# A change to a kernel

A Trainium2 kernel in Tile for eight cores. Each change is traced through the code before it is run; then its result is given, and at the end why.

## The inputs

From the reference program:

~~~python
D_MODEL = 1024
BATCH = 1
SEQ = 512
DEPTH = 1
GRID_W = 64
CTX_LEN = 256
N_HEADS = 4
D_KEY = D_MODEL // 2
D_VAL = D_MODEL
HEAD_K = D_KEY // N_HEADS
HEAD_V = D_VAL // N_HEADS
DECAY_RANK = 16
DECAY_TAU = 16.0
CHUNK = 64
D_CONV = D_MODEL
CONV_W = 3
D_FF = ((-(-8 * D_MODEL // 3)) + 255) // 256 * 256
EPS = 1e-6
IN_SPLITS = (D_KEY, D_KEY, D_VAL, D_VAL, 2 * DECAY_RANK, D_CONV, D_CONV, D_CONV, D_MODEL, D_MODEL)
N_IN = sum(IN_SPLITS)
kernel_name = "hybrid_gla_shortconv_dit_block"
_drawn_inputs = setup_float32
def setup_float32(seed: int = 0) -> dict:
    key = jax.random.key(0)
    ks = jax.random.split(key, 20)
    nrm = lambda k, shape, s: jax.random.normal(k, shape, jnp.float32) * s
    return {
        "x": nrm(ks[0], (BATCH, SEQ, D_MODEL), 1.0),
        "c": nrm(ks[1], (BATCH, D_MODEL), 1.0),
        "ctx": nrm(ks[2], (BATCH, CTX_LEN, D_MODEL), 1.0),
        "c_ctx": nrm(ks[3], (D_MODEL,), 1.0),
        "w_ada": nrm(ks[4], (DEPTH, D_MODEL, 6 * D_MODEL), 0.5 * D_MODEL ** -0.5),
        "b_ada": nrm(ks[5], (DEPTH, 6 * D_MODEL), 0.01),
        "g_mix": 1.0 + nrm(ks[6], (DEPTH, D_MODEL), 0.02),
        "w_in": nrm(ks[7], (DEPTH, D_MODEL, N_IN), D_MODEL ** -0.5),
        "w_dec_up": nrm(ks[8], (DEPTH, 2, DECAY_RANK, D_KEY), DECAY_RANK ** -0.5),
        "b_dec": nrm(ks[9], (DEPTH, 2, D_KEY), 0.1),
        "g_head": 1.0 + nrm(ks[10], (DEPTH, HEAD_V), 0.02),
        "w_gla_out": nrm(ks[11], (DEPTH, D_VAL, D_MODEL), D_VAL ** -0.5),
        "w_conv": nrm(ks[12], (DEPTH, CONV_W, D_CONV), CONV_W ** -0.5),
        "w_conv_out": nrm(ks[13], (DEPTH, D_CONV, D_MODEL), D_CONV ** -0.5),
        "w_mix_out": nrm(ks[14], (DEPTH, D_MODEL, D_MODEL), D_MODEL ** -0.5),
        "g_ffn": 1.0 + nrm(ks[15], (DEPTH, D_MODEL), 0.02),
        "w_ffn_in": nrm(ks[16], (DEPTH, D_MODEL, 2 * D_FF), D_MODEL ** -0.5),
        "w_ffn_out": nrm(ks[17], (DEPTH, D_FF, D_MODEL), D_FF ** -0.5),
        "g_final": 1.0 + nrm(ks[18], (D_MODEL,), 0.02),
    }
def setup_float32(seed=0):
    import zlib
    import numpy as np
    out = dict(_drawn_inputs(seed))
    spreads = {}
    factors = {'ctx': 14.554,
     'c_ctx': 22.611,
     'b_ada': 4.45,
     'g_mix': 6.622,
     'w_dec_up': 3.214,
     'b_dec': 64.0,
     'g_head': 176.717,
     'g_ffn': 64.0,
     'g_final': 23.818}
    for name, (base, spread) in spreads.items():
        noise = np.random.default_rng([zlib.crc32(name.encode()), seed]).standard_normal(out[name].shape)
        drawn = base * np.exp(spread * noise) if base else spread * noise
        out[name] = __import__('jax').numpy.asarray(drawn.astype(out[name].dtype))
    for name, factor in factors.items():
        out[name] = (out[name] * factor).astype(out[name].dtype)
    return out
def setup_inputs():
    return {k: jnp.asarray(v).astype(jnp.bfloat16) for k, v in setup_float32(0).items()}
~~~

## The kernel

This version passes the check below. Lines that stand in the diff are not repeated here, as marked.

~~~python
from contextlib import ExitStack
from concourse import mybir
import concourse.bass as bass
ACT = mybir.ActivationFunctionType
ALU = mybir.AluOpType
ENG = mybir.EngineType
BF = mybir.dt.bfloat16
F32 = mybir.dt.float32
U16 = mybir.dt.uint16
EPS = 1e-6
CORES = ("core_a", "core_b", "hbm")
HEAD = ("core_a", "core_b")
def input_shard_spec():
    return {
        "w_dec_up": (None, None, None, HEAD),
        "b_dec": (None, None, HEAD),
        "g_head": (None, "hbm"),
        "w_conv": (None, None, CORES),
        "w_gla_out": (None, None, CORES),
        "w_conv_out": (None, None, CORES),
        "w_mix_out": (None, None, CORES),
        "w_ffn_out": (None, CORES, None),
        "g_final": (("core_b", "hbm"),),
    }
def kernel(tc, ins, outs):
    nc = tc.nc
    out = outs[0]
    V, A, P, TE, SP = nc.vector, nc.scalar, nc.gpsimd, nc.tensor, nc.sync
    pid = SP.partition_id()
    pid_v = V.partition_id()
    with ExitStack() as es:
        sb = es.enter_context(tc.sbuf_pool(name="sb", bufs=1))
        ps = es.enter_context(tc.psum_pool(name="ps", bufs=1))
        TAGS = {"ot": "xs", "w1s": "xn", "pt": "hT", "on0": "wada1", "on1": "xc",
                "fa00": "ek0", "fa01": "eq0", "fa02": "ek1", "fa10": "eq1", "fa11": "wc", "fa12": "ekk1",
                "ccs": "ek0", "t1": "eq0", "u": "ek1", "uc": "eq1", "tga": "ekk1", "tgb": "ekk2", "gs": "sp",
                "chs": "wc", "u0": "wc", "rB0": "Sall0", "rB1": "Sall1"}
        def T(name, shape, dt=BF):
            return sb.tile(shape, dt, name=name, tag=TAGS.get(name, name))
        def PSUM(tag, n):
            def mk(name, shape=(128, 512), dt=F32):
                return ps.tile(list(shape), dt, name=name, tag=tag, bufs=n)
            return mk
        PA, PB, PC = PSUM("A", 4), PSUM("B", 2), PSUM("C", 2)
        mod1g = T("mod1g", [128, 8, 4], F32)
        mod2g = T("mod2g", [128, 8, 4], F32)
        convg = T("convg", [128, 8, 512])
        ogg = [T(f"ogg{i}", [128, 8, 256]) for i in range(2)]
        ssg = [T(f"ssg{i}", [128, 8, 2], F32) for i in range(2)]
        mgg = [T(f"mgg{i}", [128, 8, 256]) for i in range(2)]
        x1g = [T(f"x1g{i}", [128, 8, 256]) for i in range(2)]
        s1g = [T(f"s1g{i}", [128, 8, 2], F32) for i in range(2)]
        fssg = [T(f"fssg{i}", [128, 8, 1], F32) for i in range(2)]
        pg, fing = ogg, mgg
        shared = [mod1g, mod2g, convg, *ogg, *ssg, *mgg, *x1g, *s1g, *fssg]
        cc = es.enter_context(
            tc.collective(replica_groups=[list(range(8))], shared_outs=[t[:] for t in shared], sems=len(shared) + 4)
        )
        sems = iter(cc.sems)
        es.enter_context(tc.manual_schedule(engines={ENG.PE, ENG.Activation, ENG.DVE, ENG.Pool, ENG.SP}))
        def gather(dst, src, pat="R p f -> S p R f", kind="repeat"):
            sem = next(sems)
            inc = cc.remote_dma_broadcast_einops(dst[:], src, remote_sem=sem, **{kind: pat})
            cc.wait_inc(sem, inc, acquire=[dst[:]])
        def ld(t, ap, eng=SP):
            eng.dma_start(out=t, in_=ap)
        nhalf = T("nhalf", [128, 8], F32)
        P.memset(nhalf[:], -0.5)
        def rpow(o, i, eps, n):
            t = T("rp_" + str(len(rp_n)), [128, 8], F32)
            rp_n.append(0)
            P.tensor_scalar(t[:, 0:n], i, eps, None, ALU.add)
            P.tensor_tensor(o, t[:, 0:n], nhalf[:, 0:n], ALU.pow)
        rp_n = []
        par1 = T("par1", [16, 128])
        par2 = T("par2", [128, 128])
        wada1 = T("wada1", [128, 8, 256])
        xs = T("xs", [128, 4, 1024])
# ... lines 79 to 89 stand in the diff
        ld(par2[0:8, :], ins["g_mix"][0, :].rearrange("(k p) -> k p", p=128), A)
        ld(par2[8:56, :], ins["b_ada"][0, :].rearrange("(k p) -> k p", p=128), A)
        ident = T("ident", [128, 128])
        ones = T("ones", [128, 128])
        masks = T("masks", [128, 2, 64])
        inc = [T(f"inc{d}", [128, 2, 64]) for d in range(2)]
        Md = [T(f"Md{d}", [128, 2, 64]) for d in range(2)]
        Mu = [T(f"Mu{d}", [128, 128]) for d in range(2)]
        V.memset(ident[:], 0.0)
        V.memset(wup32[:], 0.0)
        V.memset(ones[:], 1.0)
        V.memset(masks[:], 1.0)
        for d in range(2):
            V.memset(inc[d][:], 0.0)
            for hf in range(2):
                V.memset(inc[d][64 * hf:64 * hf + 64, hf, :], 1.0)
            V.memset(Mu[d][:], 1.0)
        P.affine_select(out=ident[:], in_=ident[:], pattern=[[-1, 128]], compare_op=ALU.not_equal,
                        fill=1.0, base=0, channel_multiplier=1)
        for d in range(2):
            pt_, cm_ = (1, -1) if d == 0 else (-1, 1)
            for hf in range(2):
                sl = slice(64 * hf, 64 * hf + 64)
                P.affine_select(out=inc[d][sl, hf, :], in_=inc[d][sl, hf, :], pattern=[[pt_, 64]],
                                compare_op=ALU.is_ge, fill=0.0, base=0, channel_multiplier=cm_)
                P.affine_select(out=masks[sl, d, :], in_=masks[sl, d, :], pattern=[[pt_, 64]],
                                compare_op=ALU.is_ge, fill=0.0, base=0, channel_multiplier=cm_)
            P.affine_select(out=Mu[d][:], in_=Mu[d][:], pattern=[[-pt_, 128]], compare_op=ALU.is_gt, fill=0.0,
                            base=0, channel_multiplier=-cm_)
        rep = T("rep", [32, 4, 32])
        V.tensor_copy(rep[:], ident[0:32, 0:32].unsqueeze(1).to_broadcast([32, 4, 32]))
        for d in range(2):
            V.tensor_copy(Md[d][:], inc[d][:])
            for hf in range(2):
                sub = slice(64 * hf + 32 * d, 64 * hf + 32 * d + 32)
                V.tensor_scalar(Md[d][sub, hf, :], Md[d][sub, hf, :], -1.0, None, ALU.add)
                V.memset(Md[d][sub, hf, 31 + d:32 + d], 1.0)
        for d in range(2):
            ld(wup32[16 * d:16 * d + 16, 128 * d:128 * d + 128], ins["w_dec_up"][0, d, :, :])
        ld(par2[56:64, :], ins["g_ffn"][0, :].rearrange("(k p) -> k p", p=128))
        ld(par2[64:65, :], ins["g_head"][:, :])
        ld(par2[65:68, :], ins["w_conv"][0, :, :])
        ld(bd[:], ins["b_dec"][:, :, :].rearrange("o d k -> o (d k)"))
        cp = PC("cp", [128, 16], BF)
        TE.transpose(cp[:], par1[:], ident[0:16, 0:16])
        cth = T("cth", [128, 16], F32)
        cs = T("cs", [128, 2, 8])
# ... lines 137 to 143 stand in the diff
                TE.matmul(m1p[:, t, :], lhsT=wada1[:, k, t * 128:(t + 1) * 128], rhs=cs[:, :, k], start=(k == 0), stop=(k == 7))
# ... lines 145 to 150 stand in the diff
        ld(w_dd[:], w_in[0, :, 3072:3104].rearrange("(k p) n -> p k n", p=128))
        def win(t, start, n=128):
            ld(t, w_in[0, :, bass.ds(start, n)].rearrange("(k p) n -> p k n", p=128))
            return t
        hd = (pid // 2) * 128
        w_kv = T("w_kv", [128, 8, 256])
        win(w_kv[:, :, 0:128], hd + 512)
        w_q = T("w_q", [128, 8, 128])
        win(w_q[:], hd)
        win(w_kv[:, :, 128:256], pid * 128 + 1024)
        ws = {}
        for name, c0 in (("g", 2048), ("cc", 4128), ("ch", 5152), ("cb", 3104), ("ga", 6176), ("gb", 7200)):
            ws[name] = T("w_" + name, [128, 8, 128])
            win(ws[name][:], pid * 128 + c0)
            if name == "cb":
                wada2 = T("wada2", [128, 8, 512])
                ld(wada2[:], ins["w_ada"][0, :, bass.ds(pid * 512 + 2048, 512)].rearrange("(k p) n -> p k n", p=128))
        xown = T("xown", [128, 4, 128])
        ld(xown[:], ins["x"][0, :, bass.ds(pid * 128, 128)].rearrange("(t p) n -> p t n", p=128))
        wo = {}
        for name in ("w_conv_out", "w_gla_out", "w_mix_out"):
            wo[name] = T("s_" + name, [128, 8, 128])
            ld(wo[name][:], ins[name][0, :, :].rearrange("(k p) n -> p k n", p=128))
        w1 = T("w1", [128, 8, 2, 352])
        for half in range(2):
            ld(w1[:, :, half, :], ins["w_ffn_in"][0, :, bass.ds(pid * 352 + 2816 * half, 352)].rearrange("(k p) n -> p k n", p=128))
        w2 = T("w2", [128, 3, 1024])
        ld(w2[:, 0:2, :], ins["w_ffn_out"][0, 0:256, :].rearrange("(k p) n -> p k n", p=128))
# ... lines 179 to 233 stand in the diff
        V.tensor_tensor(Am[:], m1v[:, 8:16, :], b1p[:].unsqueeze(2).to_broadcast([128, 8, 2]), ALU.add)
        V.tensor_tensor(Am[:], Am[:], col("gmix", 0, 8).unsqueeze(2).to_broadcast([128, 8, 2]), ALU.mult)
        V.tensor_tensor(Bm[:], m1v[:, 0:8, :], col("bada", 0, 8).unsqueeze(2).to_broadcast([128, 8, 2]), ALU.add)
        hT = T("hT", [128, 8, 512])
# ... lines 238 to 244 stand in the diff
        def proj(pt, w, rhs, ks=range(8)):
            for k in ks:
# ... lines 247 to 253 stand in the diff
        bdr = bd[:].unsqueeze(1).to_broadcast([1, 2, 256])
        def zp_mm(j, mk):
            zp = mk(f"zp{j}", [128, 2, 256])
            TE.matmul(zp[:], lhsT=ones[0:1, :], rhs=bdr, start=True, stop=False)
            for t in range(2):
                tok = (2 * j + t) * 128
                TE.matmul(zp[:, t, :], lhsT=dds[:, tok:tok + 128], rhs=wup[:], start=False, stop=(t == 1))
            A.activation(sp[:, 2 * j:2 * j + 2, :, :].rearrange("p t d k -> p (t d k)"), zp[:].rearrange("p t n -> p (t n)"),
                         ACT.Softplus, scale=-1.0)
        I16 = 1.0 / 16.0
# ... lines 264 to 297 stand in the diff
        ctp = PC("ctp", [128, 2, 2, 128])
        for d in range(2):
            for t in range(2):
                more = t == d
                TE.matmul(ctp[:, d, t, :], lhsT=sp[:, t, d, :], rhs=Mu[d][:], start=True, stop=not more)
                if more:
                    TE.matmul(ctp[:, d, t, :], lhsT=sp[:, 1 - t, d, :], rhs=ones[:], start=False, stop=True)
        ek = [T(f"ek{d}", [128, 512], F32) for d in range(2)]
        eq = [T(f"eq{d}", [128, 512], F32) for d in range(2)]
        emid = [T(f"emid{d}", [128, 8], F32) for d in range(2)]
        edec = [T(f"edec{d}", [128, 8], F32) for d in range(2)]
        ke = [T(f"ke{d}", [128, 8, 64]) for d in range(2)]
        kk = [T(f"kk{d}", [128, 8, 64]) for d in range(2)]
        qe = [T(f"qe{d}", [128, 8, 64]) for d in range(2)]
        qi = [T(f"qi{d}", [128, 8, 64]) for d in range(2)]
        wc = T("wc", [128, 2, 256], F32)
        kkc = T("kkc", [128, 2, 256])
        vs = T("vs", [128, 6, 128])
        sT = T("sT", [128, 2, 4, 128])
        P.memset(sT[:], 0.0)
        kkT = T("kkT", [128, 2, 6, 128])
        def flat(t):
            return t[:].rearrange("p n c -> p (n c)")
        def v_proj(p, h, n):
# ... lines 322 to 331 stand in the diff
        vcp = kvc[:, 256:512].rearrange("p (t n) -> p t n", t=2)
        v_proj(vcp, hc, 2)
        lo, hi = slice(0, 32), slice(32, 64)
        scp = []
        for d in range(2):
            eqv = eq[d][:].rearrange("p (n c) -> p n c", c=64)
            ekv = ek[d][:].rearrange("p (n c) -> p n c", c=64)
            mc, oc = (31, 63) if d == 0 else (32, 0)
            A.activation(eq[d][:], flat(dfp[d]), ACT.Exp, scale=-I16)
            A.activation(ek[d][:], flat(dfp[d]), ACT.Exp, scale=I16)
            V.tensor_copy(emid[d][:], eqv[:, :, mc])
            V.tensor_tensor(edec[d][:], eqv[:, :, mc], eqv[:, :, oc], ALU.mult)
            V.memset(eqv[:, :, mc:mc + 1], 1.0)
# ... lines 345 to 354 stand in the diff
            P.tensor_tensor(qi[d][:], qe[d][:], emid[d][:].unsqueeze(2).to_broadcast([128, 8, 64]), ALU.mult)
        for d in range(2):
            sc = PC(f"scp{d}", [128, 4, 2, 64])
            qa, qb = (hi, lo) if d == 0 else (lo, hi)
            o0 = 32 * d
            for pr in range(4):
                TE.matmul(sc[:, pr, :, qa], lhsT=ke[d][:, 2 * pr:2 * pr + 2, :].rearrange("p a b -> p (a b)"), rhs=qe[d][:, 2 * pr:2 * pr + 2, qa],
                          start=True, stop=True)
                for hf in range(2):
                    n, b = 2 * pr + hf, 64 * hf
# ... lines 365 to 371 stand in the diff
                TE.transpose(kt[:, 2 + t, :], kk[d][:, 2 * t:2 * t + 2, :].rearrange("p n c -> p (n c)"), ident[:])
            if d == 0:
                A.copy(kkT[:, d, :, :], kt[:])
# ... lines 375 to 386 stand in the diff
        for d in range(2):
# ... lines 388 to 401 stand in the diff
        proj(chp, ws["ch"], hT)
        def state(step):
            for d in range(2):
                n = step if d == 0 else 7 - step
                V.scalar_tensor_tensor(Sall[d][:, step + 1, :], Sall[d][:, step, :], edec[d][:, n:n + 1], kvt[(d, step)], ALU.mult, ALU.add)
        def select(d):
            qa, qb = (hi, lo) if d == 0 else (lo, hi)
            o0 = 32 * d
            for hf in range(2):
                b = 64 * hf
                for rows, q in ((slice(b, b + 64), qa), (slice(b + o0, b + o0 + 32), qb)):
                    nr = rows.stop - rows.start
                    V.copy_predicated(sT[rows, d, :, b + q.start:b + q.stop], masks[rows, d, q].unsqueeze(1).to_broadcast([nr, 4, 32]).bitcast(U16),
                                      scp[d][rows, :, hf, q])
        select(0)
        select(1)
        for step in range(4):
            state(step)
        for d in range(2):
            A.copy(Sb[d][:, 0:4, :], Sall[d][:, 0:4, :])
        for step in range(4, 7):
            state(step)
        A.activation(sg[:], gp[:], ACT.Silu)
        for d in range(2):
            A.copy(Sb[d][:, 4:8, :], Sall[d][:, 4:8, :])
        gh16 = T("gh16", [128, 1], F32)
        V.tensor_scalar(gh16[:], col("ghead"), 16.0, None, ALU.mult)
# ... lines 429 to 434 stand in the diff
            for j in range(2):
                pr = 2 * h2 + j
                for d in range(2):
                    TE.matmul(op[:, 2 * j:2 * j + 2, :], lhsT=vs[:, 2 + pr, :], rhs=sT[:, d, pr, :], start=(j == 0 and d == 0), stop=False)
            for n in range(4 * h2, 4 * h2 + 4):
                i = n - 4 * h2
                for d in range(2):
                    TE.matmul(op[:, i, :], lhsT=Sb[d][:, n if d == 0 else 7 - n, :], rhs=qi[d][:, n, :], start=False, stop=(i == 3 and d == 1))
            opf = flat(op)
            osq = T(f"osq{h2}", [128, 256])
            A.activation(osq[:], opf, ACT.Square)
            V.scalar_tensor_tensor(og[h2][:], opf, gh16[:], sg[:, h2 * 256:(h2 + 1) * 256], ALU.mult, ALU.mult)
            gather(ogg[h2], og[h2][:])
            ssp = PB(f"ssp{h2}", [128, 2])
            for t in range(2):
                TE.matmul(ssp[:, t:t + 1], lhsT=osq[:, t * 128:(t + 1) * 128], rhs=ones[:, 0:1], start=True, stop=True)
# ... lines 451 to 485 stand in the diff
        rhs_ = {}
        def rpre(i):
            hs = T(f"hs{i}", [128, 4, 2], F32)
            rh = T(f"rh{i}", [128, 4, 2])
            sv = ssg[i][:].rearrange("p (h v) t -> p h v t", v=2)
            V.tensor_tensor(hs[:], sv[:, :, 0, :], sv[:, :, 1, :], ALU.add)
            for hh in range(2):
                hv = slice(2 * hh, 2 * hh + 2)
                P.tensor_tensor(rh[:, hv, :], hs[:, hv, :], nhalf[:, 0:4].rearrange("p (a b) -> p a b", a=2), ALU.pow)
            rhs_[i] = rh
        def rnorm(i):
            rh = rhs_[i]
            rB = T(f"rB{i}", [128, 4, 256])
            on = T(f"on{i}", [128, 8, 256])
            for hh in range(2):
                rp = PB(f"rp{i}{hh}", [128, 2, 2, 128])
                for j in range(2):
                    for t in range(2):
                        TE.matmul(rp[:, j, t, :], lhsT=rh[:, 2 * hh + j, t:t + 1].to_broadcast([128, 128]), rhs=ident[:], start=True, stop=True)
                A.copy(rB[:, 2 * hh:2 * hh + 2, :], rp[:].rearrange("p j t n -> p j (t n)"))
                for h in range(2 * hh, 2 * hh + 2):
                    V.tensor_tensor(on[:, 2 * h:2 * h + 2, :], ogg[i][:, 2 * h:2 * h + 2, :],
                                    rB[:, h, :].unsqueeze(1).to_broadcast([128, 2, 256]), ALU.mult)
            return on
        def gla_out(i, on):
            sl = slice(256 * i, 256 * i + 256)
            ygp = PA(f"ygp{i}", [128, 256])
            proj(ygp, wo["w_gla_out"], on)
            mg = T(f"mg{i}", [128, 256], F32)
            V.scalar_tensor_tensor(mg[:], tg["ga"][:, sl], 1.0, ygp[:], ALU.add, ALU.mult)
            V.tensor_tensor(mgb[i][:], mg[:], t1[:, sl], ALU.add)
            gather(mgg[i], mgb[i][:])
        MT = [(0, 128), (128, 256), (256, 352)]
        w1s = T("w1s", [128, 8, 2, 352])
        gs = T("gs", [128, 2, 512])
        def scale_w1(ks):
            for k in ks:
                V.tensor_scalar(w1s[:, k, :, :], w1[:, k, :, :], A2[:, k:k + 1], None, ALU.mult)
        def scale_w2(ms):
# ... lines 525 to 534 stand in the diff
        gla_out(0, on0)
        on1 = rnorm(1)
        gla_out(1, on1)
        m2 = T("m2", [128, 32], F32)
        V.tensor_tensor(m2[:], mod2g[:].rearrange("p r t -> p (r t)"), col("bada", 16, 32), ALU.add)
        gt1 = T("gt1", [128, 1], F32)
        V.tensor_scalar(gt1[:], m2[:, bass.ds(pid_v, 1)], 0.5, None, ALU.mult)
        sh2b = T("sh2b", [128, 8])
        V.tensor_copy(sh2b[:], m2[:, 8:16])
        gt2b = T("gt2b", [128, 8])
# ... lines 545 to 556 stand in the diff
            mxp = PA(f"mxp{i}", [128, 256])
            proj(mxp, wo["w_mix_out"], mgg[i])
            x1 = T(f"x1_{i}", [128, 256])
            V.scalar_tensor_tensor(x1[:], mxp[:], gt1[:], xoT[:, sl], ALU.mult, ALU.add)
            gather(x1g[i], x1[:])
            xq = T(f"xq{i}", [128, 256])
            A.activation(xq[:], x1[:], ACT.Square)
            s1p = PC(f"s1p{i}", [128, 2])
            for t in range(2):
                TE.matmul(s1p[:, t:t + 1], lhsT=xq[:, t * 128:(t + 1) * 128], rhs=ones[:, 0:1], start=True, stop=True)
# ... lines 567 to 584 stand in the diff
            s1 = T(f"s1_{i}", [128, 2], F32)
            V.tensor_reduce(s1[:], s1g[i][:].rearrange("p r t -> p t r"), axis=mybir.AxisListType.X, op=ALU.add)
            rr = T(f"rr{i}", [128, 2], F32)
            P.tensor_tensor(rr[:], s1[:], nhalf[:, 0:2], ALU.pow)
            r1p = PC(f"r1p{i}", [128, 2, 128])
            for t in range(2):
                TE.matmul(r1p[:, t, :], lhsT=rr[:, t:t + 1].to_broadcast([128, 128]), rhs=identf[:], start=True, stop=True)
            r1 = T(f"r1_{i}", [128, 256], F32)
            A.copy(r1[:], flat(r1p))
            r1s[i] = r1
            x1o[i] = T(f"x1o{i}", [128, 2, 128])
            V.tensor_copy(x1o[i][:], x1g[i][:, bass.ds((pid_v % 4) * 2, 2), bass.ds((pid_v // 4) * 128, 128)])
        def ffn1(i, m):
            sl = slice(256 * i, 256 * i + 256)
            a, b = MT[m]
            n = b - a
            fp = PA(f"fp{i}{m}", [128, 2, 256])
            for half in range(2):
                for k in range(8):
                    TE.matmul(fp[0:n, half, :], lhsT=w1s[:, k, half, a:b], rhs=x1g[i][:, k, :], start=(k == 0), stop=(k == 7))
            if m == 0 and i == 0:
                ffn_norm(0)
                ffn_norm(1)
            fa = T(f"fa{i}{m}", [128, 2, 256], F32)
            V.tensor_tensor(fa[0:n], fp[0:n], r1s[i][0:n, :].unsqueeze(1).to_broadcast([n, 2, 256]), ALU.mult)
            fs = T(f"fs{i}{m}", [128, 256])
            A.activation(fs[0:n], fa[0:n, 0, :], ACT.Silu, bias=bf[0:n, 0, m:m + 1])
            V.scalar_tensor_tensor(f[0:n, m, sl], fa[0:n, 1, :], bf[0:n, 1, m:m + 1], fs[0:n], ALU.add, ALU.mult)
        pt = T("pt", [128, 2, 8, 256])
        def ffn2(i):
            for t in range(2):
                tok = 256 * i + 128 * t
                for ch in range(2):
                    pp2 = PA(f"pp{i}{t}{ch}")
                    for m, (a, b) in enumerate(MT):
                        n = b - a
                        TE.matmul(pp2[:], lhsT=f[0:n, m, tok:tok + 128], rhs=w2[0:n, m, ch * 512:(ch + 1) * 512], start=(m == 0), stop=(m == 2))
                    dst = pt[:, i, 4 * t + 2 * ch:4 * t + 2 * ch + 2, :].rearrange("p a b -> p (a b)")
                    if ch == 0:
                        A.copy(dst, pp2[:])
                    else:
                        V.tensor_copy(dst, pp2[:])
            gather(pg[i], pt[:, i, :, :], pat="R p S f -> S p R f", kind="rearrange")
        def total(i):
            xf = PB(f"xf{i}", [128, 256])
            for j in range(2):
                TE.matmul(xf[:, j * 128:(j + 1) * 128], lhsT=x1o[i][:, j, :], rhs=ident[:], start=(j == 0), stop=False)
            for s in range(8):
# ... lines 633 to 642 stand in the diff
            V.tensor_reduce(fs2[:], fssg[i][:].rearrange("p (t c) o -> p t (c o)", c=4), axis=mybir.AxisListType.X, op=ALU.add)
            rf = T(f"rf{i}", [128, 2], F32)
            rpow(rf[:], fs2[:], 1024.0 * EPS, 2)
# ... lines 646 to 655 stand in the diff
        ffn1(1, 2)
        total(0)
        ffn2(1)
        final(0)
        total(1)
        final(1)
~~~

## The check

Each version is built for the chip and then run in the instruction-level simulator with its race detector on. The run must end, and the outputs must be finite and agree with the reference within bounds. A version can fail by a data race, a semaphore race, a deadlock, NaN or inf, wrong values, a read of memory that it has not written, or a refusal by the build. The simulator fills memory that was never written with NaN and refuses most reads of bytes that still belong to an earlier tile. Tile gives a tile its slot at its first write; tiles of one tag take their slots in the order in which the code first writes them, while other ready work may be reordered; a deadlock over slots is found when the kernel is built.

## Change 1, to the kernel above

~~~diff
--- before.py
+++ after.py
@@ -79,11 +79,11 @@
         xc = T("xc", [128, 2, 1024])
         wup32 = T("wup32", [32, 256])
         bd = T("bd", [1, 256])
-        ld(wada1[:], ins["w_ada"][0, :, bass.ds(pid * 256, 256)].rearrange("(k p) n -> p k n", p=128))
         ld(par1[0:8, :], ins["c"][0, :].rearrange("(k p) -> k p", p=128), A)
         ld(par1[8:16, :], ins["c_ctx"][:].rearrange("(k p) -> k p", p=128), A)
         for tt in range(4):
             ld(xs[:, tt, :], ins["x"][0, tt * 128:(tt + 1) * 128, :])
+        ld(wada1[:], ins["w_ada"][0, :, bass.ds(pid * 256, 256)].rearrange("(k p) n -> p k n", p=128))
         ld(xc[:], ins["ctx"][0, :, :].rearrange("(t p) n -> p t n", p=128))
         PROW = {"gmix": 0, "bada": 8, "gffn": 56, "ghead": 64, "wconv": 65}
         NPAR = 68
@@ -137,7 +137,51 @@
         A.activation(cth[:], cp[:], ACT.Tanh, scale=0.5)
         V.scalar_tensor_tensor(cs[:].rearrange("p a b -> p (a b)"), cth[:], 1.0, cp[:], ALU.add, ALU.mult)
         warm = T("warm", [128, 1], F32)
-        A.activation(warm[:], ones[:, 0:1], ACT.Softplus)
+        junk = T("junk", [128, 256])
+        ssx = T("ssx", [128, 6], F32)
+        rx = T("rx", [128, 6], F32)
+        xn = T("xn", [128, 6, 1024])
+        xtp = [PA(f"xtp{j}", [128, 2, 512], BF) for j in range(4)]
+        xcp = []
+        def srct(i):
+            return xs[:, i, :] if i < 4 else xc[:, i - 4, :]
+        def stat(i):
+            if i in (0, 1, 3, 5):
+                A.activation(xn[:, i, :], srct(i), ACT.Square, accum_out=ssx[:, i:i + 1])
+            else:
+                V.scalar_tensor_tensor(xn[:, i, :], srct(i), 1.0, srct(i), ALU.mult, ALU.mult, accum_out=ssx[:, i:i + 1])
+            rpow(rx[:, i:i + 1], ssx[:, i:i + 1], 1024.0 * EPS, 1)
+        def norm(i):
+            V.tensor_scalar(xn[:, i, :], srct(i), rx[:, i:i + 1], 32.0, ALU.mult, ALU.mult)
+        def trans(i):
+            for k in range(8):
+                dst = xtp[k // 2][:, k % 2, i * 128:(i + 1) * 128] if i < 4 else xcp[k // 4][:, k % 4, (i - 4) * 128:(i - 3) * 128]
+                TE.transpose(dst, xn[:, i, k * 128:(k + 1) * 128], ident[:])
+        def heat(n):
+            hp = PC("heat")
+            for _ in range(n):
+                TE.matmul(hp[:], lhsT=ident[:], rhs=xs[:, 0, 0:512], start=True, stop=True)
+        wupp = PC("wupp", [128, 256])
+        TE.matmul(wupp[:], lhsT=rep[:].rearrange("p a b -> p (a b)"), rhs=wup32[:], start=True, stop=True)
+        wup = T("wup", [128, 256])
+        pp = PC("pp", [128, 128], BF)
+        TE.transpose(pp[:, 0:NPAR], par2[0:NPAR, :], ident[0:NPAR, 0:NPAR])
+        pcol = T("pcol", [128, NPAR], F32)
+        def col(name, i=0, n=1):
+            return pcol[:, PROW[name] + i:PROW[name] + i + n]
+        stat(0)
+        stat(1)
+        stat(2)
+        norm(0)
+        trans(0)
+        norm(1)
+        trans(1)
+        stat(3)
+        A.copy(pcol[:], pp[:, 0:NPAR])
+        A.copy(wup[:], wupp[:])
+        norm(2)
+        trans(2)
+        norm(3)
         m1p = PC("m1p", [128, 2, 2])
         for t in range(2):
             for k in range(8):
@@ -145,6 +189,7 @@
         m1s = T("m1s", [128, 4], F32)
         V.tensor_scalar(m1s[:], m1p[:].rearrange("p a b -> p (a b)"), 0.5, None, ALU.mult)
         gather(mod1g, m1s[:])
+        trans(3)
         w_in = ins["w_in"]
         w_dd = T("w_dd", [128, 8, 32])
         P.memset(w_dd[0:1, 0, 0:1], 0.0)
@@ -179,55 +224,17 @@
         ld(w2[0:96, 2, :], ins["w_ffn_out"][0, 256:352, :])
         gfin = T("gfin", [128, 256])
         ld(gfin[:], ins["g_final"][:].partition_broadcast(128))
-        junk = T("junk", [128, 256])
-        ssx = T("ssx", [128, 6], F32)
-        rx = T("rx", [128, 6], F32)
-        xn = T("xn", [128, 6, 1024])
-        xtp = [PA(f"xtp{j}", [128, 2, 512], BF) for j in range(4)]
-        xcp = []
-        def srct(i):
-            return xs[:, i, :] if i < 4 else xc[:, i - 4, :]
-        def stat(i):
-            if i in (0, 1, 3, 4, 5):
-                A.activation(xn[:, i, :], srct(i), ACT.Square, accum_out=ssx[:, i:i + 1])
-            else:
-                V.scalar_tensor_tensor(xn[:, i, :], srct(i), 1.0, srct(i), ALU.mult, ALU.mult, accum_out=ssx[:, i:i + 1])
-            rpow(rx[:, i:i + 1], ssx[:, i:i + 1], 1024.0 * EPS, 1)
-        def norm(i):
-            V.tensor_scalar(xn[:, i, :], srct(i), rx[:, i:i + 1], 32.0, ALU.mult, ALU.mult)
-        def trans(i):
-            for k in range(8):
-                dst = xtp[k // 2][:, k % 2, i * 128:(i + 1) * 128] if i < 4 else xcp[k // 4][:, k % 4, (i - 4) * 128:(i - 3) * 128]
-                TE.transpose(dst, xn[:, i, k * 128:(k + 1) * 128], ident[:])
-        wpp = PC("wpp")
-        for _ in range(9):
-            TE.matmul(wpp[:], lhsT=ident[:], rhs=wada1[:, 0:2, :].rearrange("p a b -> p (a b)"), start=True, stop=True)
-        wupp = PC("wupp", [128, 256])
-        TE.matmul(wupp[:], lhsT=rep[:].rearrange("p a b -> p (a b)"), rhs=wup32[:], start=True, stop=True)
-        wup = T("wup", [128, 256])
-        pp = PC("pp", [128, 128], BF)
-        TE.transpose(pp[:, 0:NPAR], par2[0:NPAR, :], ident[0:NPAR, 0:NPAR])
-        pcol = T("pcol", [128, NPAR], F32)
-        def col(name, i=0, n=1):
-            return pcol[:, PROW[name] + i:PROW[name] + i + n]
-        stat(0)
-        stat(1)
-        stat(2)
-        norm(0)
-        trans(0)
-        norm(1)
-        trans(1)
-        stat(3)
-        V.tensor_copy(pcol[:], pp[:, 0:NPAR])
-        V.tensor_copy(wup[:], wupp[:])
+        xcp.extend(PB(f"xcp{j}", [128, 4, 256], BF) for j in range(2))
+        stat(5)
+        stat(4)
+        A.activation(warm[:], ones[:, 0:1], ACT.Softplus)
+        heat(4)
         b1p = T("b1p", [128, 8], F32)
         V.tensor_scalar(b1p[:], col("bada", 8, 8), 1.0, None, ALU.add)
-        norm(2)
-        trans(2)
-        norm(3)
-        trans(3)
-        stat(4)
-        stat(5)
+        norm(5)
+        trans(5)
+        norm(4)
+        trans(4)
         m1v = mod1g[:].rearrange("p r (t c) -> p (r t) c", c=2)
         Am = T("Am", [128, 8, 2], F32)
         Bm = T("Bm", [128, 8, 2], F32)
@@ -238,7 +245,7 @@
         hc = T("hc", [128, 8, 256])
         for k in range(8):
             pin = xtp[k // 2][:, k % 2, :]
-            if k % 2 == 0 or k == 7:
+            if k < 4:
                 V.tensor_scalar(hT[:, k, :], pin, Am[:, k, 0:1], Bm[:, k, 0:1], ALU.mult, ALU.add)
             else:
                 A.activation(hT[:, k, :], pin, ACT.Identity, scale=Am[:, k, 0:1], bias=Bm[:, k, 0:1])
@@ -247,7 +254,7 @@
                 TE.matmul(pt[:], lhsT=w[:, k, :], rhs=rhs[:, k, :], start=(k == 0), stop=(k == 7))
         dds = T("dds", [128, 768])
         def dd_proj(p, h):
-            for i, k in enumerate((0, 2, 4, 6, 7, 1, 3, 5)):
+            for i, k in enumerate((0, 4, 1, 2, 5, 3, 6, 7)):
                 j = i % 4
                 TE.matmul(p[32 * j:32 * j + 32, :], lhsT=w_dd[:, k, :], rhs=h[:, k, :], start=(i < 4), stop=(i >= 4))
         sp = T("sp", [128, 6, 2, 128])
@@ -264,34 +271,24 @@
         ddp = PC("ddp")
         dd_proj(ddp, hT)
         A.copy(dds[:, 256:768], ddp[:])
-        norm(4)
-        norm(5)
+        for k in range(8):
+            V.tensor_scalar(hc[:, k, :], xcp[k // 4][:, k % 4, :], Am[:, k, 1:2], Bm[:, k, 1:2], ALU.mult, ALU.add)
         kp = PA("kp")
         proj(kp, w_kv[:, :, 0:128], hT, range(0, 3))
-        zp_mm(1, PB)
-        zp_mm(2, PB)
-        xcp.extend(PB(f"xcp{j}", [128, 4, 256], BF) for j in range(2))
-        trans(4)
-        trans(5)
-        for k in range(8):
-            pin = xcp[k // 4][:, k % 4, :]
-            if k in (2, 5, 7):
-                A.activation(hc[:, k, :], pin, ACT.Identity, scale=Am[:, k, 1:2], bias=Bm[:, k, 1:2])
-            else:
-                V.tensor_scalar(hc[:, k, :], pin, Am[:, k, 1:2], Bm[:, k, 1:2], ALU.mult, ALU.add)
+        zp_mm(1, PA)
+        zp_mm(2, PA)
         proj(kp, w_kv[:, :, 0:128], hT, range(3, 8))
-        qp = PA("qp")
-        proj(qp, w_q, hT, range(0, 3))
         ddc = PC("ddc", [128, 256])
         dd_proj(ddc, hc)
         V.tensor_copy(dds[:, 0:256], ddc[:])
-        proj(qp, w_q, hT, range(3, 6))
+        qp = PA("qp")
+        proj(qp, w_q, hT, range(0, 3))
         zp_mm(0, PC)
         A.activation(warm[:], ones[:, 0:1], ACT.Exp)
-        proj(qp, w_q, hT, range(6, 8))
+        proj(qp, w_q, hT, range(3, 8))
         dfp = []
         for d in range(2):
-            p = PA(f"df{d}", [128, 4, 128])
+            p = PB(f"df{d}", [128, 4, 128])
             for t in range(4):
                 TE.matmul(p[:, t, :], lhsT=sp[:, 2 + t, d, :], rhs=Md[d][:].rearrange("p a b -> p (a b)"), start=True, stop=True)
             dfp.append(p)
@@ -322,10 +319,9 @@
             for t in range(n):
                 for k in range(8):
                     TE.matmul(p[:, t, :], lhsT=h[:, k, t * 128:(t + 1) * 128], rhs=w_kv[:, k, 128:256], start=(k == 0), stop=(k == 7))
-        vp = PB("vp", [128, 4, 128])
+        vp = PA("vp", [128, 4, 128])
         v_proj(vp, hT, 4)
-        V.tensor_copy(vs[:, 2:6, :], vp[:])
-        kvc = PB("kvc", [128, 512])
+        kvc = PA("kvc", [128, 512])
         kcp = kvc[:, 0:256]
         for k in range(8):
             TE.matmul(kcp, lhsT=w_kv[:, k, 0:128], rhs=hc[:, k, :], start=(k == 0), stop=(k == 7))
@@ -345,10 +341,11 @@
             V.scalar_tensor_tensor(flat(qe[d]), qp[:], 128.0 ** -0.5, eq[d][:], ALU.mult, ALU.mult)
             V.memset(ekv[:, :, mc:mc + 1], 1.0)
             V.tensor_tensor(flat(ke[d]), kp[:], ek[d][:], ALU.mult)
-            (V if d == 0 else P).tensor_tensor(kk[d][:], ke[d][:], eqv[:, :, oc:oc + 1].to_broadcast([128, 8, 64]), ALU.mult)
+            V.tensor_tensor(kk[d][:], ke[d][:], eqv[:, :, oc:oc + 1].to_broadcast([128, 8, 64]), ALU.mult)
             if d == 1:
                 A.activation(wc[:].rearrange("p a b -> p (a b)"), ctp[:].rearrange("p d t n -> p (d t n)"), ACT.Exp, scale=-I16)
                 V.tensor_tensor(kkc[:], kcp.unsqueeze(1).to_broadcast([128, 2, 256]), wc[:], ALU.mult)
+                A.copy(vs[:, 2:6, :], vp[:])
                 A.copy(vs[:, 0:2, :], vcp)
                 A.activation(warm[:], ones[:, 0:1], ACT.Silu)
         for d in range(2):
@@ -365,7 +362,7 @@
                     TE.matmul(sc[b + o0:b + o0 + 32, pr, hf, qb], lhsT=ke[d][:, n, qb], rhs=qe[d][:, n, qb], start=True, stop=True)
             scp.append(sc)
         for d in range(2):
-            kt = PA(f"kTp{d}", [128, 6, 128], BF)
+            kt = PB(f"kTp{d}", [128, 6, 128], BF)
             for t in range(2):
                 TE.transpose(kt[:, t, :], kkc[:, d, t * 128:(t + 1) * 128], ident[:])
             for t in range(4):
@@ -375,12 +372,10 @@
             else:
                 V.tensor_copy(kkT[:, d, :, :], kt[:])
         ccp = PA("ccp")
-        proj(ccp, ws["cc"], hT)
-        ccs = T("ccs", [128, 512], F32)
-        A.copy(ccs[:], ccp[:])
+        proj(ccp, ws["cc"], hT, range(0, 3))
         Sall = [T(f"Sall{d}", [128, 8, 128], F32) for d in range(2)]
         Sb = [T(f"Sb{d}", [128, 8, 128]) for d in range(2)]
-        s0p = PB("s0p", [128, 2, 128])
+        s0p = PC("s0p", [128, 2, 128])
         for d in range(2):
             for t in range(2):
                 TE.matmul(s0p[:, d, :], lhsT=kkT[:, d, t, :], rhs=vs[:, t, :], start=(t == 0), stop=(t == 1))
@@ -388,14 +383,17 @@
             A.copy(Sall[d][:, 0, :], s0p[:, d, :])
         kvt = {}
         for d in range(2):
-            kvp = [mk(f"kv{d}{hf}", [128, 4, 128]) for hf, mk in ((0, PA), (1, PA if d == 0 else PB))]
+            kvp = [mk(f"kv{d}{hf}", [128, 4, 128]) for hf, mk in ((0, PA if d == 0 else PB), (1, PA if d == 0 else PB))]
             for pr in range(4) if d == 0 else range(3, -1, -1):
                 for hf in range(2):
                     n = 2 * pr + hf
                     sl = slice(64 * hf, 64 * hf + 64)
                     TE.matmul(kvp[hf][:, pr, :], lhsT=kkT[sl, d, 2 + pr, :], rhs=vs[sl, 2 + pr, :], start=True, stop=True)
                     kvt[(d, n if d == 0 else 7 - n)] = kvp[hf][:, pr, :]
-        gp = PA("gp")
+        proj(ccp, ws["cc"], hT, range(3, 8))
+        ccs = T("ccs", [128, 512], F32)
+        A.copy(ccs[:], ccp[:])
+        gp = PC("gp")
         proj(gp, ws["g"], hT)
         sg = T("sg", [128, 512], F32)
         chp = PA("chp")
@@ -429,6 +427,9 @@
         u = T("u", [128, 8, 64], F32)
         uc = T("uc", [128, 8, 64], F32)
         V.tensor_tensor(flat(u), chp[:], ccs[:], ALU.mult)
+        V.tensor_scalar(flat(uc), flat(u), col("wconv", 1), None, ALU.mult)
+        V.scalar_tensor_tensor(uc[:, :, 1:64], u[:, :, 0:63], col("wconv", 0), uc[:, :, 1:64], ALU.mult, ALU.add)
+        V.scalar_tensor_tensor(uc[:, :, 0:63], u[:, :, 1:64], col("wconv", 2), uc[:, :, 0:63], ALU.mult, ALU.add)
         og = [T(f"og{i}", [128, 256]) for i in range(2)]
         for h2 in range(2):
             op = PC(f"op{h2}", [128, 4, 64])
@@ -451,35 +452,19 @@
             ssr = T(f"ssr{h2}", [128, 2], F32)
             V.tensor_scalar(ssr[:], ssp[:], 128.0 * EPS, None, ALU.add)
             gather(ssg[h2], ssr[:])
-        u0 = T("u0", [128, 8, 64], F32)
-        A.mul(flat(uc), flat(u), col("wconv", 1))
-        A.mul(flat(u0), flat(u), col("wconv", 0))
-        P.tensor_tensor(uc[:, :, 1:64], u0[:, :, 0:63], uc[:, :, 1:64], ALU.add)
+        identf = T("identf", [128, 128], F32)
+        V.tensor_scalar(identf[:], ident[:], 32.0, None, ALU.mult)
         cbp = PA("cbp")
         proj(cbp, ws["cb"], hT)
-        V.scalar_tensor_tensor(uc[:, :, 0:63], u[:, :, 1:64], col("wconv", 2), uc[:, :, 0:63], ALU.mult, ALU.add)
         cm = T("cm", [128, 512])
         V.tensor_tensor(cm[:], cbp[:], flat(uc), ALU.mult)
         gather(convg, cm[:])
         tg = {}
-        for name in ("ga", "gb"):
+        def gate(name):
             p = PA(name + "p")
             proj(p, ws[name], hT)
             tg[name] = T("t" + name, [128, 512], F32)
             A.activation(tg[name][:], p[:], ACT.Tanh, scale=0.5)
-        m2p = PB("m2p", [128, 4])
-        for t in range(4):
-            for k in range(8):
-                TE.matmul(m2p[:, t:t + 1], lhsT=wada2[:, k, t * 128:(t + 1) * 128], rhs=cs[:, 0, k:k + 1], start=(k == 0), stop=(k == 7))
-        m2s = T("m2s", [128, 4], F32)
-        V.tensor_scalar(m2s[:], m2p[:], 0.5, None, ALU.mult)
-        xop = PC("xop", [128, 4, 128], BF)
-        for t in range(4):
-            TE.transpose(xop[:, t, :], xown[:, t, :], ident[:])
-        xoT = T("xoT", [128, 512])
-        A.copy(xoT[:], flat(xop))
-        identf = T("identf", [128, 128], F32)
-        V.tensor_scalar(identf[:], ident[:], 32.0, None, ALU.mult)
         t1 = T("t1", [128, 512], F32)
         mgb = [T(f"mgb{i}", [128, 256]) for i in range(2)]
         rpbs = {}
@@ -525,10 +510,23 @@
             for m in ms:
                 n = MT[m][1] - MT[m][0]
                 V.tensor_tensor(w2[0:n, m, :], w2[0:n, m, :], gs[0:n, :, :].rearrange("p a b -> p (a b)"), ALU.mult)
+        gate("ga")
         rpre(0)
         rpre(1)
+        m2p = PC("m2p", [128, 4])
+        for t in range(4):
+            for k in range(8):
+                TE.matmul(m2p[:, t:t + 1], lhsT=wada2[:, k, t * 128:(t + 1) * 128], rhs=cs[:, 0, k:k + 1], start=(k == 0), stop=(k == 7))
+        m2s = T("m2s", [128, 4], F32)
+        V.tensor_scalar(m2s[:], m2p[:], 0.5, None, ALU.mult)
         gather(mod2g, m2s[:])
         on0 = rnorm(0)
+        gate("gb")
+        xop = PC("xop", [128, 4, 128], BF)
+        for t in range(4):
+            TE.transpose(xop[:, t, :], xown[:, t, :], ident[:])
+        xoT = T("xoT", [128, 512])
+        A.copy(xoT[:], flat(xop))
         ycp = PA("ycp")
         proj(ycp, wo["w_conv_out"], convg)
         V.scalar_tensor_tensor(t1[:], tg["gb"][:], 1.0, ycp[:], ALU.add, ALU.mult)
@@ -545,12 +543,21 @@
         V.tensor_copy(gt2b[:], m2[:, 24:32])
         A2 = T("A2", [128, 8], F32)
         V.scalar_tensor_tensor(A2[:], m2[:, 16:24], 1.0, col("gffn", 0, 8), ALU.add, ALU.mult)
-        scale_w1(range(0, 3))
         for hh in range(2):
             gr = PB(f"gr{hh}", [128, 4, 128])
             for j in range(4):
                 TE.matmul(gr[:, j, :], lhsT=gt2b[:, 4 * hh + j:4 * hh + j + 1].to_broadcast([128, 128]), rhs=ident[:], start=True, stop=True)
             A.copy(gs[:, hh, :], flat(gr))
+        bfp = PC("bfp", [128, 2, 3])
+        for half in range(2):
+            for m, (a, b) in enumerate(MT):
+                for k in range(8):
+                    TE.matmul(bfp[0:b - a, half, m:m + 1], lhsT=w1[:, k, half, a:b], rhs=sh2b[:, k:k + 1], start=(k == 0), stop=(k == 7))
+        bf = T("bf", [128, 2, 3], F32)
+        A.copy(bf[:, :, 0:2], bfp[:, :, 0:2])
+        A.copy(bf[0:96, :, 2:3], bfp[0:96, :, 2:3])
+        scale_w1(range(0, 8))
+        heat(2)
         x1s = []
         for i in range(2):
             sl = slice(256 * i, 256 * i + 256)
@@ -567,18 +574,9 @@
             s1r = T(f"s1r{i}", [128, 2], F32)
             V.tensor_scalar(s1r[:], s1p[:], 128.0 * EPS, None, ALU.add)
             gather(s1g[i], s1r[:])
-            if i == 0:
-                scale_w1(range(3, 6))
-            else:
-                scale_w1(range(6, 8))
-        bfp = PC("bfp", [128, 2, 3])
-        for half in range(2):
-            for m, (a, b) in enumerate(MT):
-                for k in range(8):
-                    TE.matmul(bfp[0:b - a, half, m:m + 1], lhsT=w1[:, k, half, a:b], rhs=sh2b[:, k:k + 1], start=(k == 0), stop=(k == 7))
-        bf = T("bf", [128, 2, 3], F32)
-        A.copy(bf[:, :, 0:2], bfp[:, :, 0:2])
-        A.copy(bf[0:96, :, 2:3], bfp[0:96, :, 2:3])
+            if i == 1:
+                scale_w2(range(3))
+        heat(5)
         f = T("f", [128, 3, 512])
         r1s, x1o = {}, {}
         def ffn_norm(i):
@@ -633,10 +631,10 @@
                 TE.matmul(xf[:], lhsT=ident[:], rhs=pg[i][:, s, :], start=False, stop=(s == 7))
             xg = T(f"xg{i}", [128, 256])
             fss = T(f"fss{i}", [128, 1], F32)
+            A.activation(junk[:], xf[:], ACT.Square, accum_out=fss[:])
             V.tensor_tensor(xg[:], xf[:], gfin[:], ALU.mult)
-            A.activation(junk[:], xf[:], ACT.Square, accum_out=fss[:])
+            gather(fssg[i], fss[:])
             gather(fing[i], xg[:])
-            gather(fssg[i], fss[:])
         ot = T("ot", [128, 4, 1024])
         def final(i):
             fs2 = T(f"fs2{i}", [128, 2], F32)
@@ -646,10 +644,9 @@
             for t in range(2):
                 tt = 2 * i + t
                 V.tensor_scalar(ot[:, tt, :], fing[i][:, 4 * t:4 * t + 4, :].rearrange("p a b -> p (a b)"), rf[:, t:t + 1], 32.0, ALU.mult, ALU.mult)
-                ld(out[0, tt * 128:(tt + 1) * 128, :], ot[:, tt, :])
+                ld(out[0, tt * 128:(tt + 1) * 128, :], ot[:, tt, :], SP if t == 0 or i == 0 else A)
         for m in range(3):
             ffn1(0, m)
-            scale_w2([m])
         ffn1(1, 0)
         ffn2(0)
         ffn1(1, 1)
~~~

### Trace

1. The diff, hunk by hunk.
- Load of `wada1` moves behind the four `xs` loads on SP.
- Statistics, norm and transpose helpers, `wupp`, `pp`, `pcol`, `wup` move ahead of `m1p`. `warm` Softplus moves later. New `heat(n)` on PSUM tag C reads `xs`. The copies of `pcol` and `wup` go to ScalarE.
- `trans(3)` follows `gather(mod1g, ...)`.
- `xcp` (tag B), `stat(5)`, `stat(4)` (now VectorE), `heat(4)`, norms and transposes of 5 and 4 come before `Am`.
- `hT` split becomes `k < 4`; the `dd_proj` order changes.
- `hc` entirely on VectorE; `zp1`, `zp2` to tag A; `df` to B.
- `vp`, `kvc` to A; the `vs[:, 2:6]` copy to ScalarE, later.
- `kk[1]` on VectorE; `kTp` to B; `ccp` split; `s0p`, `gp` to C; `kv1x` to B.
- Convolution taps on VectorE, `u0` gone; `identf` earlier; `gate` function; `m2p` to C; `xop` later.
- `bfp` and `scale_w1` earlier, `heat(2)`, `heat(5)`, `scale_w2(range(3))` once.
- `fssg` gathered before `fing`; one output DMA from ScalarE.

2. Early part, names and writers. Does each moved read have its bytes? `wupp` reads `rep` and `wup32`, both produced above `cp`. `pp` reads `par2[0:68]`; rows 0-7, 8-55, 56-63, 64, 65-67 are all loaded above. `col` reads `pcol`, and its first use is `b1p`, after `A.copy(pcol[:], ...)`. `PROW` and `NPAR` precede the helpers. `xcp.extend(...)` stands before `trans(5)`, which is the first to index it. The ScalarE copies read PSUM and write SBUF, which is legal. Closed.

3. Early part, tag C with two slots. The PE order is `cp`, `wupp`, `pp`, `m1p`, `heat`, `ddp`. `pp` needs `cp`, freed by the `cs` instruction. `m1p` needs `wupp` or `pp`, freed by the two ScalarE copies. Those stand behind `cth` and the squares of 0, 1 and 3, none of which waits on a later PE instruction. Could VectorE hold the chain? It runs `stat(2)`, norms 0 to 3, then `m1s`. `norm(3)` needs only `rx` from GpSimd, and `m1s` needs `m1p`, which PE issues before `trans(3)`. `heat(4)` takes the slot of `wupp` or `pp`, and nothing reads it. No cycle.

4. SP and GpSimd. `P.memset(w_dd[0:1, 0, 0:1], 0.0)` holds back the `w_dd` load, and GpSimd now does `rpow` for 0 to 3 before it. Those need `xs`, whose loads SP issues before `wada1`, `xc` and `w_dd`. `m1s` needs `wada1`, also issued earlier. The memset therefore waits on no later SP work. Closed.

5. Is `xs` still valid for the late heats? `ot` shares tag `xs`, and its first write is in `final(0)`, after `heat(5)`. Rows `xs[:, 0, 0:512]` are loaded, and both operands are bf16. The `heat` output is 128×512 fp32, one bank. The old `wada1` read is gone, so `on0` in that slot is only freer. Closed.

6. Normalisation. Index sets: `hT` k=0..3 read `xtp0`, `xtp1` on VectorE, and k=4..7 read `xtp2`, `xtp3` on ScalarE, so the two engines share no bank. `hc` waits for `trans(4)`, which PE issues before `ddp`; VectorE runs norms 5 and 4 before `Am`. In `dd_proj` the order (0,4,1,2,5,3,6,7) names each k once. Row group j gets trips j and j+4, with `start` on i<4 and `stop` on i>=4; the four groups lie in four quadrants, and the Trainium skill's PSUM page makes clearing per bank and quadrant. Closed.

7. Tag A, four slots. `xtp0..3` are released by the `hT` loop; `kp`, `zp1`, `zp2`, `qp` take them. `vp` and `kvc` can take the `zp` slots after their Softplus, which needs no later PE work. If rotation gave them other slots, `kp` is freed by `ke[1]`, which depends on `df1`, issued by PE before `vp`. `ccp`, `kv00`, `kv01` and `chp` take between them the slots of `kp`, `qp` (freed by `qe[1]`), `vp` (freed by the ScalarE `vs` copy) and `kvc` (freed by `kkc` and the `vcp` copy). Those ScalarE copies follow `wc` and `kkc`, which need `ctp` and `kcp`, both earlier on PE. `cbp`, `gap`, `gbp` and `ycp` follow, once `ccs`, `u` and the states have read. Closed.

8. Tag B, two slots. `xcp0,1` are freed by `hc`, `df0,1` by the four exponentials, `kTp0` by the ScalarE copy and `kTp1` by the VectorE copy, and `kv10,11` by states 0 to 6. `ssp0` follows; `op0` already needs `Sb` from those states. `rp` and `gr` follow their ScalarE copies. Closed.

9. Tag C in the middle is the riskiest place. The order is `ddp`, `ddc`, `zp0`, `ctp`, `scp0`, `scp1`, `s0p`, `gp`, `op0`, `op1`. `scp1` waits for `ctp`, freed by the ScalarE `wc`, which stands behind exponentials only. `s0p` then waits for `scp0`, whose last reader is `select(0)`, later in the text than `s0p`. Does `select(0)` wait on `s0p`? VectorE runs the `kkT[1]` copy, `select(0)`, `select(1)`, then `state(0)`. The copy needs `kTp1`, issued by PE before `s0p`; the selects need `scp`, `masks` and `sT`. Only `state(0)` needs `Sall`. So both selects can run while PE waits.
`gp` takes `scp1`'s slot after `select(1)`. `op0` takes `s0p`'s after the `Sall` copies, and `op1` takes `gp`'s after the Silu. The Silu needs no `op`. The line `select(0)` ahead of `state(step)` closes the cycle question.

10. `ccp` stays open over k=0..2, then `s0p` and `kv` run, then k=3..7. Does any `start` clear its bits? `s0p`, `kv` and `ccp` are separate tiles of a bank each, so no. ScalarE reaches `ccs` after the `Sall` copies; those need `s0p`, before the second part. Closed.

11. Convolution. `uc` = u·w1, then `uc[1:64] += u[0:63]`·w0, then `uc[0:63] += u[1:64]`·w2. The removed lines used the same taps. Output and `in1` are the same bytes at the same positions, and `u` is a separate tag (`ek1` against `eq1`). The pointer scalars are fp32 `pcol`. Values agree.

12. Late tags. In C: `m2p` after the `op` reads, then `xop`, `bfp`, `heat`, `s1p0`, `s1p1`, `heat`, `r1p`. Each reader (`m2s`, `xoT`, `bf`, `s1r`) precedes the need. `t1` needs `tg["gb"]`, written by `gate("gb")` above. `hs` on VectorE now precedes `m2s`; the `ssg` gathers do not depend on `mod2g`, so the wait ends. `bfp` reads unscaled `w1`, and `w1s` is a separate tile. `scale_w2(range(3))` runs once, inside `if i == 1`, so `w2` is multiplied once, after both `gs` copies and before `ffn2(0)`.

13. Shared buffers. `pg` is `ogg` and `fing` is `mgg`. A core sends `pg[0]` only after `x1g[0]` arrived from every core, which needs every `mgg[0]`, hence every `on0` read of `ogg[0]`. `fing[0]` follows `pg[0]` from all, hence each core's `mxp0`. Sending `fssg` first touches its own buffer, and each gather still takes its own semaphore from the iterator. The ScalarE output DMA reads `ot` rows that VectorE wrote; Tile tracks that dependency. Closed.

14. Weighing. No step left a fault. The riskiest new access is `s0p` in `scp0`'s slot, closed by `select(0)` standing before `state(0)` on VectorE. The remaining doubt is in the internals of the collective calls. The forecast is a pass.

Verdict before the run: it passes the check (chance of passing: 85 in 100).

### Result

The version passed the check.

## Why change 1 passed

A near version deadlocked:

~~~text
concourse.bass_interp.DeadlockException: Deadlock detected!
Tile on0_835 (needed by I-842, InstTensorTensor from kernel.py::492) is waiting for a slot of tag 'wada1' of pool 'sb' (bufs=1); all of that tag's slots are held by wada1_128.
If the tiles on a line above must be live at the same time, raise bufs= for their tag or give some of them another tag.
Core 0, ins I-843, InstTensorTensor from kernel.py::492 deadlocked waiting for instruction I-842, InstTensorTensor from kernel.py::492 to start in instruction I-843
Core 0, ins I-850, InstTensorTensor from kernel.py::492 deadlocked waiting for instruction I-843, InstTensorTensor from kernel.py::492 to start in instruction I-850
[cut]
~~~

From that version to this one:

~~~diff
--- before.py
+++ after.py
@@ -161,5 +161,5 @@
             hp = PC("heat")
             for _ in range(n):
-                TE.matmul(hp[:], lhsT=ident[:], rhs=wada1[:, 0:2, :].rearrange("p a b -> p (a b)"), start=True, stop=True)
+                TE.matmul(hp[:], lhsT=ident[:], rhs=xs[:, 0, 0:512], start=True, stop=True)
         wupp = PC("wupp", [128, 256])
         TE.matmul(wupp[:], lhsT=rep[:].rearrange("p a b -> p (a b)"), rhs=wup32[:], start=True, stop=True)
~~~

The weak place is the operand of `heat`, called early as `heat(4)` and late as `heat(2)` and `heat(5)`. Whatever it reads keeps its slot until the last of these calls.

The near version read `wada1`. `TAGS` maps `"on0": "wada1"` and the pool has `bufs=1`, so the first write of `on0`, the multiply in `rnorm(0)`, needs the slot back. The release waits for the late heats. TensorE, kept in code order by `manual_schedule`, reaches them only after `gla_out(0, on0)`, whose `proj(ygp, wo["w_gla_out"], on)` needs `on0`. That is a cycle. The message names `on0_835`, I-842 and the holder `wada1_128`; it does not name the holding reader. That reader is the late heats: the operand of `heat` is all that the repair changes, and `heat(4)` stands before `rnorm(0)`.

This version reads `xs[:, 0, 0:512]`. The tag `xs` is taken over by `ot`, first written in `final(0)`, after `heat(5)`; the late heats need nothing from `ot`. With no heat on `wada1`, its last printed reads are the `m1p` matmuls, well before `on0`.

The deciding rule, from the code and message: with one slot per tag, the last read of the old tile must not wait on the new tile's first write. The near version gave no program, so nothing of it reaches a chip.

The trace in hindsight. The forecast was right. Step 5 decided it: it put the first write of `ot` after `heat(5)` and noted that the old `wada1` read is gone, so that `on0` gets that slot more freely. It did not draw the cycle that a `wada1` operand would make, and step 14 ranked `s0p` as the riskiest access instead.

Step 1 is false in "`bfp` and `scale_w1` earlier": the slices k = 0 to 2 were scaled before the `gr` loop and are now scaled after it and after `bfp`; only the slices k = 3 to 7 move earlier. Nothing rests on it.

The pass settles that the tags of steps 3 and 7 to 9 do not deadlock when the kernel is built and, for the simulator, that the buffer reuse of step 13 raises no race; it does not show which slot each tile took. Step 14 leaves the collective internals open.

To carry over. When a warm-up matmul is called at several places in a kernel with one slot per tag, find which later tile takes over its operand's tag. Check that the operand's last read on TensorE does not stand behind work that needs that later tile.
